# A change to a kernel

A Trainium2 kernel in raw Bass. Each change is traced through the code before it is run; then its result is given, and at the end why.

## The inputs

From the reference program:

~~~python
D_MODEL = 1024
BATCH = 1
SEQ = 256
DEPTH = 1
SSM_EXPAND = 2
SSM_D_INNER = SSM_EXPAND * D_MODEL
SSM_HEAD_DIM = 64
SSM_HEADS = SSM_D_INNER // SSM_HEAD_DIM
SSM_GROUPS = 4
SSM_STATE = 128
SSM_CONV = 4
SSM_CHUNK = 128
SSM_CONV_DIM = SSM_D_INNER + 2 * SSM_GROUPS * SSM_STATE
ATT_HEADS = 16
ATT_HEAD_DIM = 64
ATT_WIDTH = ATT_HEADS * ATT_HEAD_DIM
IDX_HEADS = 8
IDX_HEAD_DIM = 64
TOPK_MAX = 256
Q_BLOCK = 128
NEG_INF = -1e30
MEM_LEN = 256
X_HEADS = 4
X_HEAD_DIM = D_MODEL // X_HEADS
MOE_GROUPS = 4
MOE_EXPERTS_PER_GROUP = 8
MOE_EXPERTS = MOE_GROUPS * MOE_EXPERTS_PER_GROUP
MOE_TOPK = 2
MOE_HIDDEN = 512
EPS = 1e-6
IN_SPLIT_SIZES = (SSM_D_INNER, SSM_CONV_DIM, SSM_HEADS,
                  ATT_WIDTH, ATT_HEAD_DIM, ATT_HEAD_DIM,
                  IDX_HEADS * IDX_HEAD_DIM, IDX_HEAD_DIM, IDX_HEADS,
                  D_MODEL, D_MODEL)
D_IN_PROJ = sum(IN_SPLIT_SIZES)
kernel_name = "hybrid_ssd_dsa_hmoe_block"
~~~

The reference program's inputs, by name, type and shape:

~~~text
x: float32 [1, 256, 1024]
mem: float32 [1, 256, 1024]
norm_mix: float32 [1, 1024]
w_in: float32 [1, 1024, 8936]
conv_w: float32 [1, 3072, 4]
conv_b: float32 [1, 3072]
dt_bias: float32 [1, 32]
a_log: float32 [1, 32]
d_skip: float32 [1, 32]
ssm_norm: float32 [1, 2048]
w_ssm_out: float32 [1, 2048, 1024]
w_att_out: float32 [1, 1024, 1024]
w_mix_out: float32 [1, 1024, 1024]
norm_x: float32 [1, 1024]
norm_mem: float32 [1, 1024]
w_xq: float32 [1, 1024, 1024]
w_xkv: float32 [1, 1024, 2048]
w_xo: float32 [1, 1024, 1024]
norm_moe: float32 [1, 1024]
w_rg: float32 [1, 1024, 4]
b_rg: float32 [1, 4]
w_re: float32 [1, 1024, 32]
b_re: float32 [1, 32]
w_e_gate: float32 [1, 32, 1024, 512]
w_e_up: float32 [1, 32, 1024, 512]
w_e_down: float32 [1, 32, 512, 1024]
norm_final: float32 [1024]
~~~

## The kernel

This version passes the check below. Parts that the changes do not touch are left out, as marked.

~~~python
import concourse.bass as bass
from concourse import mybir
from contextlib import ExitStack
F32 = mybir.dt.float32
F32R = mybir.dt.float32r
I32 = mybir.dt.int32
ACT = mybir.ActivationFunctionType
ALU = mybir.AluOpType
AXX = mybir.AxisListType.X
P = 128
SEQ, D = 256, 1024
NT = SEQ // P
KT = D // P
EPS = 1e-6
D_INNER, N_STATE, N_GROUPS, SSM_HEADS, HEAD = 2048, 128, 4, 32, 64
# ... lines 16 to 18 left out
EXPERTS, GROUPS, PER_GROUP, HID = 32, 4, 8, 512
CAP = 64
PAIRS = EXPERTS // 2
MAX_PASSES = SEQ // CAP
# ... lines 23 to 28 left out
MOE_SLOTS = 8
# ... lines 30 to 32 left out
def hybrid_block(nc, x, mem, norm_mix, w_in, conv_w, conv_b, dt_bias, a_log, d_skip, ssm_norm,
# ... lines 34 to 36 left out
    with ctx:
        def sb(name, shape, dt=F32):
            return ctx.enter_context(nc.sbuf_tensor(name, shape, dt))
        def sem(name):
            return ctx.enter_context(nc.semaphore(name))
# ... lines 42 to 48 stand in the diff
            at[region] = base + total
            total += kb * KB
        ctx.enter_context(nc.sbuf_tensor("arena", [P, (total + 64) // 4], F32))
        def place(name, shape, region, dt=F32, skip=0):
            return nc.alloc_sbuf_tensor_at(name, shape, dt, offset=at[region] + skip)
        raw_w = place("raw_w", [P, RING, UNIT], "raw")
        lo_w = place("lo_w", [P, RING, UNIT], "raw", F32R)
        hi_w = place("hi_w", [P, HI_RING, UNIT], "hi", F32R)
        zs = place("zs", [P, 16, SEQ], "zs")
        y_hi = place("y_hi", [P, 16, SEQ], "zs", F32R)
        gates = place("gates", [P, 16, SEQ], "gates")
        xdt = place("xdt", [P, NT, D_INNER], "xdt")
        ysT = place("ysT", [P, 16, SEQ], "ys")
        y_lo = place("y_lo", [P, 16, SEQ], "ys", F32R)
        bc = place("bc", [P, 8, SEQ], "bc")
        a_hi = place("a_hi", [P, 8, SEQ], "bc", F32R)
        qT = place("qT", [P, 8, SEQ], "q")
        a_lo = place("a_lo", [P, 8, SEQ], "q", F32R)
        xres = place("xres", [P, NT, D], "x")
        u_lo = place("u_lo", [P, KT, SEQ], "x", F32R)
        u_hi = place("u_hi", [P, KT, SEQ], "u", F32R)
        outb = place("outb", [P, NT, D], "ys")
        def two_halves(name, *places):
            return [place(f"{name}_{h}", [P, 2048], region, skip=kb * KB) for h, (region, kb) in enumerate(places)]
        moe_slot = [two_halves("gate_a", ("zs", 0), ("zs", 8)), two_halves("gate_b", ("gates", 0), ("gates", 8)),
                    two_halves("up_a", ("xdt", 0), ("xdt", 8)), two_halves("up_b", ("raw", 24), ("raw", 32)),
# ... lines 75 to 89 stand in the diff
        tri = sb("tri", [P, P])
        ones = sb("ones", [P, P])
        iota64 = sb("iota64", [P, CAP])
        prm = sb("prm", [P, 448])
        wr = sb("wr", [P, KT, 36])
        st = sb("st", [P, 480])
        flat_xdt = xdt[:, :, :].rearrange("p a b -> p (a b)")
        flat_ys = ysT[:, :, :].rearrange("p a b -> p (a b)")
        flat_work = work[:, :, :].rearrange("p a b -> p (a b)")
        flat_qi = qiT[:, :, :].rearrange("p a b -> p (a b)")
# ... lines 100 to 102 left out
        kxT = flat_xdt[:, 0:2048].rearrange("p (k t) -> p k t", k=KT)
        vx = memn
        xn1 = flat_ys[:, 2048:4096].rearrange("p (i d) -> p i d", i=NT)
        qxT = flat_ys[:, 0:2048].rearrange("p (k t) -> p k t", k=KT)
        xn2 = xn1
        tT = qxT
        raw = flat_work[:, 0:3 * 260].rearrange("p (n w) -> p n w", n=3)
        cacc = flat_work[:, 780:780 + 512].rearrange("p (n w) -> p n w", n=2)
        rel = flat_work[:, 1536:1536 + 1536].rearrange("p (n w) -> p n w", n=2)
        prob = work[:, 0:4, :]
        probT = work[:, 4:6, :]
        albi = flat_qi[:, 0:768].rearrange("p (h w) -> p h w", h=2)
        seg = work[:, 0:4, :]
        mdec = work[:, 4:8, :]
        ysq = flat_work[:, 3072:3072 + 512].rearrange("p (n w) -> p n w", n=2)
        pX = flat_work[:, 0:2048].rearrange("p (n w) -> p n w", n=4)
        pXT = flat_work[:, 2048:3072].rearrange("p (n w) -> p n w", n=2)
        tr_tmp = flat_work[:, 3584:4608].rearrange("p (n w) -> p n w", n=2)
        mix_tmp = flat_work[:, 512:1024].rearrange("p (n w) -> p n w", n=2)
        rs_bc = flat_work[:, 0:256]
# ... lines 123 to 125 left out
        g_mix, g_mem, g_x, g_moe = (prm[:, 136 + 8 * i:144 + 8 * i] for i in range(4))
# ... lines 127 to 133 left out
        dA = prm[:, 384:448].rearrange("p (i h) -> p i h", i=NT)
        flat_cb = cbm[:, :, :].rearrange("p a b -> p (a b)")
        cwrow = flat_cb[0:24, 0:512]
        prow = flat_cb[0:40, 768:896]
# ... lines 138 to 154 stand in the diff
        bank = [ctx.enter_context(nc.psum_tensor(f"bank{i}", [P, 512], F32)) for i in range(8)]
        acc_bank = [[bank[0], bank[1]], [bank[6], bank[7]]]
        landed = [sem(f"landed{s}") for s in range(RING)]
        moe_landed = [[sem(f"moe_landed{s}_{h}") for h in range(2)] for s in range(MOE_SLOTS)]
        hi_done = sem("hi_done")
        lo_done = sem("lo_done")
# ... lines 161 to 176 left out
        xn_ready = sem("xn_ready")
# ... lines 178 to 203 left out
        gn_ms, gn_rstd = sem("gn_ms"), sem("gn_rstd")
        xs_ready, xmx_ready, xexp_done, xpn_ready, xpt_ready, xpt_evac, xo_ready, xo_evac = (
            sem(n) for n in ("xs_ready", "xmx_ready", "xexp_done", "xpn_ready", "xpt_ready", "xpt_evac",
                             "xo_ready", "xo_evac"))
# ... lines 208 to 215 stand in the diff
            sem(n) for n in ("moe_done", "f_ssq", "f_ms", "f_rstd", "f_out", "stored"))
        GATE, UP, DOWN = (0, 6), 2, 4
        steps = (["k", "ki", "tm0", "tm1"] + [f"qi{b}" for b in range(4)] + [f"bc{b}" for b in range(8)]
# ... lines 219 to 223 left out
        STEP = {s: n for n, s in enumerate(steps)}
# ... lines 225 to 231 left out
        def cols(w, c0, n):
            return w[0, :, c0:c0 + n].rearrange("(p t) n -> p t n", t=KT)
        def rows(w, half, c0):
            return w[0, 512 * half:512 * half + 512, c0:c0 + 512].rearrange("(t p) n -> p t n", p=P)
        units, LAST_STEP = [("kk", None, KT), ("tm", None, KT)], {"kk": "ki", "tm": "tm1"}
        for kind, w, c0, n in (("qi", w_in, C_QI, 2), ("bc", w_in, C_B, 4), ("xs", w_in, C_XS, 8), ("q", w_in, C_Q, 4),
# ... lines 238 to 240 left out
            for j in range(n):
# ... lines 242 to 251 left out
                else:
                    units.append((f"{kind}{j}", cols(w, c0 + 256 * j, 256), KT))
# ... lines 254 to 257 left out
        UN = {u[0]: n for n, u in enumerate(units)}
        PIECES = [[(0, C_K, HEAD), (HEAD, C_K, HEAD), (2 * HEAD, C_KI, HEAD), (3 * HEAD, C_KI, HEAD)],
                  [(SM_V, C_V, HEAD), (SM_WI, C_WI, IDX_HEADS), (SM_DT, C_DT, SSM_HEADS)]]
        def unit_len(n):
            return KT * TM_W if n == UN["tm"] else UNIT
# ... lines 263 to 283 left out
        def _(sp):
            def load_half(s, e, w, h):
                t = HID * D // P // w.shape[3]
                src = w[0:1, bass.ds(e, 1), :, :].rearrange("o e (p t) n -> p (o e t) n", p=P)
                sp.dma_start(moe_slot[s][h][:, :].rearrange("p (t n) -> p t n", t=t // 2),
                             src[:, t // 2 * h:t // 2 * h + t // 2, :])\
                    .then_inc(moe_landed[s][h], 16)
# ... lines 291 to 293 left out
            small_dmas = [(prow[0:24, :], conv_b[0, :].rearrange("(b p) -> b p", p=P)),
# ... lines 295 to 297 left out
                          (dtb, dt_bias[0:1, :].to_broadcast([P, SSM_HEADS])),
                          (alog, a_log[0:1, :].to_broadcast([P, SSM_HEADS])),
                          (g_mem, norm_mem[0, :].rearrange("(p t) -> p t", t=KT)),
                          (g_x, norm_x[0, :].rearrange("(p t) -> p t", t=KT)),
                          (g_moe, norm_moe[0, :].rearrange("(p t) -> p t", t=KT)),
# ... lines 303 to 309 left out
            sp.dma_start(g_mix, norm_mix[0, :].rearrange("(p t) -> p t", t=KT)).then_inc(gmix_in, 16)
# ... lines 311 to 333 left out
            def load_two(kind, pair, w, used, turns):
                for h in range(2):
                    sp.wait_ge(used, 2 * turns - 1 + h)
# ... lines 337 to 384 left out
        def _(pool):
# ... lines 386 to 437 left out
            for m in LOW_ON_POOL:
                pool.wait_ge(hi_done, m + 1)
                nc.gpsimd.tensor_tensor(lo_w[:, m % RING, :], raw_w[:, m % RING, :],
                                        hi_w[:, m % HI_RING, :].bitcast(F32), ALU.subtract).then_inc(lo_pool, 1)
# ... lines 442 to 455 left out
            pool.wait_ge(cb_done, N_GROUPS)
            pool.wait_ge(prm_ready, 2)
            for b in range(SSM_HEADS // 2):
                for a in range(2):
# ... lines 460 to 465 left out
                    nc.gpsimd.tensor_tensor(mdec[:, 2 * ((b + 1) % 2) + a, :], seg[:, 2 * (b % 2) + a, :],
                                            cbm[:, h // 8, :], ALU.mult).then_inc(m_ready, 1)
# ... lines 468 to 471 left out
        def _(act):
# ... lines 473 to 526 left out
            def evac(name, dst, scale=1.0, src=None):
# ... lines 528 to 532 left out
                nc.scalar.activation(dst, src, ACT.Copy, scale=scale).then_inc(evac_act, 1)
# ... lines 534 to 541 left out
            for name, d in (("k", kz), ("ki", kiz)):
# ... lines 543 to 545 left out
                nc.scalar.activation(d[64:128, 1, :], bank[n % 2][64:128, 0:SEQ], ACT.Copy).then_inc(evac_act, 1)
# ... lines 547 to 565 left out
            def conv_out(n):
                act.wait_ge(conv_done, n + 1)
                dst = bc[:, n, :] if n < 8 else ysT[:, n - 8, :]
                nc.scalar.activation(dst, cacc[:, n % 2, :], ACT.Silu).then_inc(conv_silu, 1)
# ... lines 570 to 590 left out
            def values_hi(b):
                act.wait_ge(pv_ready, b + 1)
                nc.scalar.activation(a_hi[:, b, :], bank[6 + b % 2][:, 0:SEQ], ACT.Copy).then_inc(pv_evac, 1)
# ... lines 594 to 614 left out
            def gated_hi(b):
                act.wait_ge(yg_ready, b + 1)
                nc.scalar.activation(y_hi[:, b, :], ysT[:, b, :], ACT.Copy, scale=sgain[:, b:b + 1])\
# ... lines 618 to 629 left out
            nc.scalar.activation(zs[:, :, :], zs[:, :, :], ACT.Silu).then_inc(zsilu, 1)
# ... lines 631 to 653 left out
            for b in range(8):
                split_hi_through(UN[f"so{b}"] + 2)
                if b >= 1:
                    act.wait_ge(mix_ready, b)
                    nc.scalar.activation(a_hi[:, b - 1, :], mix_tmp[:, (b - 1) % 2, :], ACT.Copy).then_inc(mix_hi, 1)
            act.wait_ge(mix_ready, 8)
            nc.scalar.activation(a_hi[:, 7, :], mix_tmp[:, 1, :], ACT.Copy).then_inc(mix_hi, 1)
# ... lines 661 to 673 left out
            for h in range(X_HEADS):
# ... lines 675 to 682 left out
                if h >= 1:
                    for c in range(2):
                        act.wait_ge(xo_ready, 2 * (h - 1) + c + 1)
                        nc.scalar.activation(a_hi[:, 2 * (h - 1) + c, :], bank[6 + c][:, 0:SEQ], ACT.Copy)\
                            .then_inc(xo_evac, 1)
            for c in range(2):
                act.wait_ge(xo_ready, 2 * (X_HEADS - 1) + c + 1)
                nc.scalar.activation(a_hi[:, 2 * (X_HEADS - 1) + c, :], bank[6 + c][:, 0:SEQ], ACT.Copy)\
# ... lines 691 to 696 stand in the diff
            nc.scalar.activation(rt[:, 96:98], rt[:, 96:98], ACT.Exp).then_inc(rexp_done, 1)
# ... lines 698 to 710 stand in the diff
                for c in range(2):
                    last = nc.scalar.activation(junk[:, 2 * i + c, :], acc_bank[i][c][:, :], ACT.Square,
                                                accum_out=st[:, 128 + 2 * i + c:129 + 2 * i + c])
                last.then_inc(f_ssq, 1)
# ... lines 715 to 718 left out
        def _(dve):
# ... lines 720 to 724 left out
            tt, ts_, stt = nc.vector.tensor_tensor, nc.vector.tensor_scalar, nc.vector.scalar_tensor_tensor
            group, split, split_groups = [0], [0], [0]
            def split_lo_through(n):
                while split[0] <= min(n, len(units) - 1):
# ... lines 729 to 734 left out
                    tt(lo_w[:, m % RING, 0:w], raw_w[:, m % RING, 0:w], hi_w[:, m % HI_RING, 0:w].bitcast(F32),
                       ALU.subtract).then_inc(lo_done, 1)
# ... lines 737 to 740 left out
            def norm_rows(n, src, dst):
# ... lines 742 to 746 left out
                for i in range(NT):
                    ts_(dst[:, i, :], src[:, i, :], st[:, c + 2 + i:c + 3 + i], None, ALU.mult).then_inc(xn_ready, 1)
            def columns_of(i, gain, hiT, loT, tiles=1):
                def low(i, q, g):
                    dve.wait_ge(tr_hi, g + 1)
                    blk = (slice(None), slice(4 * q, 4 * q + 4), slice(P * i, P * i + P))
                    tt(loT[blk], tr_tmp[:, g % 2, :].rearrange("p (k t) -> p k t", k=4), hiT[blk].bitcast(F32),
                       ALU.subtract).then_inc(tr_evac, 1)
                before = None
                for ii in range(i, i + tiles):
                    for q in range(2):
# ... lines 758 to 761 left out
                        ps = bank[2 + g % 2][:, :].rearrange("p (k t) -> p k t", k=4)
                        gb = gain[:, 4 * q:4 * q + 4].unsqueeze(2).to_broadcast([P, 4, P])
                        tt(tr_tmp[:, g % 2, :].rearrange("p (k t) -> p k t", k=4), ps, gb, ALU.mult)\
                            .then_inc(tr_gain, 1)
                        if before is not None:
# ... lines 767 to 770 left out
            def columns_f32(i, gain, dstT):
                for q in range(2):
                    g = group[0]
                    dve.wait_ge(tr_ready, g + 1)
                    tt(dstT[:, 4 * q:4 * q + 4, P * i:P * i + P],
                       bank[2 + g % 2][:, :].rearrange("p (k t) -> p k t", k=4),
                       gain[:, 4 * q:4 * q + 4].unsqueeze(2).to_broadcast([P, 4, P]), ALU.mult).then_inc(tr_evac, 1)
# ... lines 778 to 792 left out
            hb = dtb.unsqueeze(1).to_broadcast([P, NT, SSM_HEADS])
            link(tt(r, small_tm[:, :, SM_DT - SM_V:SM_DT - SM_V + SSM_HEADS], hb, ALU.add))
            link(ts_(dt, r, 0.0, None, ALU.max))
            stt(e1, dt, -2.0, r, ALU.mult, ALU.add).then_inc(dt_exp_in, 1)
# ... lines 797 to 829 left out
            def topk_round(i):
                lo, hi = ((0, 128), (128, 384))[i]
# ... lines 832 to 835 left out
            def cb_out(g):
                dve.wait_ge(cb_ready, g + 1)
                ps = bank[4 + g % 2]
                tt(cbm[:, g, 0:128], ps[:, 0:128], tri[:, :], ALU.mult)
                nc.vector.tensor_copy(cbm[:, g, 128:256], ps[:, 128:256])
                tt(cbm[:, g, 256:384], ps[:, 256:384], tri[:, :], ALU.mult).then_inc(cb_done, 1)
# ... lines 842 to 849 left out
            for n in range(24):
# ... lines 851 to 860 left out
                stt(cbuf, rb[:, 0:256], cw[:, 0, ch:ch + 1], cbuf, ALU.mult, ALU.add).then_inc(conv_done, 1)
# ... lines 862 to 867 left out
            for j in range(4):
# ... lines 869 to 872 left out
                if j == 1:
                    link(ts_(selm[:, :], isc[:, :], TAKEN, -1.0, ALU.is_equal, ALU.add))
                    stt(selm[:, :], selm[:, :], -NEG, caus[:, :], ALU.mult, ALU.add).then_inc(mask_ready, 1)
# ... lines 876 to 963 left out
            def att_gate(b):
# ... lines 965 to 968 left out
                tt(gates[:, 8 + b, :], bank[n % 2][:, 0:SEQ], gates[:, 8 + b, :], ALU.mult).then_inc(evac_dve, 1)
            for b in range(8):
                att_gate(b)
                if b == 1:
                    dve.wait_ge(ssq_mm, 16)
                    link(ts_(rs_bc, bank[2][:, 0:SEQ], 1.0 / D_INNER, EPS, ALU.mult, ALU.add))
# ... lines 975 to 983 left out
            for b in range(8):
# ... lines 985 to 993 left out
                tt(m, bank[n % 2][:, 0:SEQ], gates[:, b, :], ALU.mult).then_inc(evac_dve, 1)
# ... lines 995 to 997 left out
                tt(a_lo[:, b, :], m, a_hi[:, b, :].bitcast(F32), ALU.subtract).then_inc(mix_lo, 1)
            def residual_and_norm(prefix, nn, dst, between=None):
                split_lo_through(UN[f"{prefix}00"] + 2)
                for c in range(2):
                    for i in range(NT):
# ... lines 1003 to 1007 left out
                        if between is not None and c == 1 and i == 1:
                            between()
                        if c == 1:
# ... lines 1011 to 1015 left out
                            ts_(dst[:, i, :], xres[:, i, :], r, None, ALU.mult).then_inc(xn_ready, 1)
# ... lines 1017 to 1025 left out
            def cross_lo(h):
                for c in range(2):
                    b = 2 * h + c
                    dve.wait_ge(xo_evac, b + 1)
                    tt(a_lo[:, b, :], bank[6 + c][:, 0:SEQ], a_hi[:, b, :].bitcast(F32), ALU.subtract)\
# ... lines 1031 to 1046 left out
                nc.vector.tensor_copy(pXT[:, 0, 0:256], bank[2][:, 0:256])
                nc.vector.tensor_copy(pXT[:, 1, 0:256], bank[2][:, 256:512]).then_inc(xpt_evac, 1)
                if h >= 1:
                    cross_lo(h - 1)
# ... lines 1051 to 1063 stand in the diff
            glog = L[:, :, 0:4]
            gmx = rt[:, 72:74]
            ge = rt[:, 80:88].rearrange("p (i n) -> p i n", i=NT)
            dexp = rt[:, 96:98]
# ... lines 1068 to 1076 left out
            def over(v, n):
                return v.unsqueeze(2).to_broadcast([P, NT, n])
            def first_max(dst, src, rev, n, vmax):
                link(nc.vector.tensor_reduce(out=vmax, in_=src, axis=AXX, op=ALU.max))
                link(tt(dst, src, over(vmax, n), ALU.is_equal))
                link(tt(dst, dst, rev.unsqueeze(1).to_broadcast([P, NT, n]), ALU.mult))
# ... lines 1083 to 1085 left out
            tt(ge, glog, over(gmx, GROUPS), ALU.subtract).then_inc(rexp_in, 1)
            link(ts_(oh2[:, :, 0:4], oh_g, -1.0, -NEG, ALU.add, ALU.mult))
            link(tt(em.rearrange("p i (g e) -> p i g e", g=GROUPS),
                    L[:, :, 4:36].rearrange("p i (g e) -> p i g e", g=GROUPS),
                    oh2[:, :, 0:4].unsqueeze(3).to_broadcast([P, NT, GROUPS, PER_GROUP]), ALU.add))
            first_max(oh1, em, rev32, EXPERTS, v1)
            link(stt(em, oh1, 3 * NEG, em, ALU.mult, ALU.add))
            first_max(oh2, em, rev32, EXPERTS, v2)
            tt(dexp, v2, v1, ALU.subtract).then_inc(rexp_in, 1)
# ... lines 1095 to 1100 left out
            link(nc.vector.reciprocal(tmp2, tmp2))
            link(tt(v1, pg, tmp2, ALU.mult))
            link(tt(v2, v1, dexp, ALU.mult))
            link(tt(oh1, oh1, over(v1, EXPERTS), ALU.mult))
# ... lines 1105 to 1111 stand in the diff
            dve.wait_ge(rpos, 1)
            link(tt(pm, bank[5][:, 0:64].rearrange("p (i n) -> p i n", i=NT), msk, ALU.mult))
            link(ts_(pos_all[:, :, 0:EXPERTS], pm, -1.0, None, ALU.add))
            select(0)
            for k in range(1, MAX_PASSES):
                ts_(pos_all[:, :, EXPERTS * k:EXPERTS * k + EXPERTS], pm, -1.0 - CAP * k, None, ALU.add)
            link(nc.vector.tensor_reduce(out=rt[:, 500:501], in_=bank[5][:, 64:96], axis=AXX, op=ALU.max))
            link(ts_(rt[:, 501:502], rt[:, 500:501], CAP + 0.5, 1.0, ALU.is_gt, ALU.add))
            for k in range(2, MAX_PASSES):
                link(stt(rt[:, 501:502], rt[:, 500:501], CAP * k + 0.5, rt[:, 501:502], ALU.is_gt, ALU.add))
            ts_(n_it[:, 0:1], rt[:, 501:502], float(PAIRS), None, ALU.mult)
# ... lines 1123 to 1154 stand in the diff
                    .then_inc(f_ms, 1)
            dve.wait_ge(gainf_in, 16)
            for i in range(NT):
                dve.wait_ge(f_rstd, i + 1)
                for c in range(2):
                    last = stt(outb[:, i, 512 * c:512 * c + 512], acc_bank[i][c][:, :], st[:, 136 + i:137 + i],
# ... lines 1161 to 1163 left out
        def _(pe):
            mm, tp = nc.tensor.matmul, nc.tensor.transpose
# ... lines 1166 to 1169 left out
            def product(dst, left, right, first, last):
                mm(dst, left[0], right[0], start=first, stop=False)
                mm(dst, left[0], right[1], start=False, stop=False)
                return mm(dst, left[1], right[0], start=False, stop=last)
            u_parts, m_parts, a_parts, y_parts = (u_hi, u_lo), (u_hi, m_lo), (a_hi, a_lo), (y_hi, y_lo)
            def transposes_of(xn, i, split=True):
                pe.wait_ge(xn_ready, group[0] // 2 + 1)
                for q in range(2):
# ... lines 1178 to 1180 left out
                    for k in range(4):
                        last = tp(bank[2 + g % 2][:, P * k:P * k + P], xn[:, i, 4 * q + k::KT], ident[:, :])
# ... lines 1183 to 1192 left out
            def fm_step(name, w, c0, act_parts, nk=KT):
                b = bank_of(name)
                for k in range(nk):
                    last = product(b[:, 0:SEQ], [x[:, k, c0:c0 + P] for x in w], [x[:, k, :] for x in act_parts],
                                   k == 0, k == nk - 1)
                last.then_inc(proj_ready, 1)
            def tm_steps(prefix, c, act_parts, sem=None, halves=None):
                banks = {}
                for half in range(2):
                    w = use_unit(f"{prefix}{c}{half}")
                    if sem is not None:
# ... lines 1204 to 1220 left out
            for i in range(NT):
                b = bank_of(f"tm{i}")
                for k in range(KT):
                    last = product(b[:, 0:TM_W], [x[:, k, P * i:P * i + P] for x in u_parts],
                                   [x[:, k, :] for x in w], k == 0, k == KT - 1)
                last.then_inc(proj_ready, 1)
            pe.wait_ge(prm_in, 16 * N_PRM)
            for k in range(CONV_K):
                tp(bank[4][:, 24 * k:24 * k + 24], cwrow[:, k::CONV_K], ident[0:24, 0:24])
            tp(bank[4][:, 96:136], prow[:, :], ident[0:40, 0:40])
            mm(bank[5][:, 0:16], sel2[:, :], drow[:, :], start=True, stop=True).then_inc(prm_tr, 1)
            def indexer(b):
# ... lines 1233 to 1237 left out
                mm(bank[4][:, 0:256].rearrange("p (a s) -> p a s", a=2), qiT[:, b, 0:P], kiz[:, :, 0:P],
                   start=True, stop=True)
                mm(bank[5][:, :].rearrange("p (a s) -> p a s", a=2), qiT[:, b, P:SEQ], kiz[:, :, :],
# ... lines 1241 to 1253 left out
            for b in range(16):
# ... lines 1255 to 1257 left out
                if b == 3:
# ... lines 1259 to 1261 left out
                    mm(bank[6][:, 64:96], ones[:, :], dA[:, 0, :], start=True, stop=True).then_inc(acs_ready, 1)
# ... lines 1263 to 1282 left out
            def scores(b):
                wait_evac(pe, f"q{b}")
                if b == 0:
                    pe.wait_ge(cb_done, N_GROUPS)
# ... lines 1287 to 1397 left out
            def x_scores(h):
                for i in range(NT):
# ... lines 1400 to 1403 left out
                    for c in range(2):
                        last = mm(bank[4 + i][:, 0:256], qxT[:, 2 * h + c, P * i:P * i + P], kxT[:, 2 * h + c, :],
# ... lines 1406 to 1408 left out
            for h in range(X_HEADS):
# ... lines 1410 to 1414 left out
                for m in range(2):
                    for i in range(NT):
                        last = tp(bank[2][:, 256 * m + P * i:256 * m + P * i + P],
                                  pX[:, 2 * (h % 2) + i, P * m:P * m + P], ident[:, :])
                last.then_inc(xpt_ready, 1)
                pe.wait_ge(xpt_evac, h + 1)
                for c in range(2):
# ... lines 1422 to 1425 left out
                    for m in range(2):
                        f0 = 256 * h + P * c
                        last = mm(bank[6 + c][:, 0:SEQ], vx[:, m, f0:f0 + P], pXT[:, m, 0:256],
# ... lines 1429 to 1433 left out
            for i in range(NT):
                transposes_of(xn2, i, split=False)
                pe.wait_ge(tr_evac, 14 + 2 * i)
                for k in range(KT):
                    last = mm(bank[4][:, 36 * i:36 * i + 36], tT[:, k, P * i:P * i + P], wr[:, k, :],
                              start=(k == 0), stop=(k == KT - 1))
            last.then_inc(rl_ready, 1)
            wait_evac(pe, "xo11")
            def residual_sum(i, c):
                return mm(acc_bank[i][c][:, :], ident[:, :], xres[:, i, 512 * c:512 * c + 512], start=True,
                          stop=False, skip_group_check=True)
# ... lines 1445 to 1448 left out
            mm(bank[5][:, 0:32], tri[:, :], m_t[:, 0, :], start=True, stop=True)
            mm(bank[5][:, 32:64], ones[:, :], m_t[:, 0, :], start=True, stop=False)
            mm(bank[5][:, 32:64], tri[:, :], m_t[:, 1, :], start=False, stop=True)
# ... lines 1452 to 1463 stand in the diff
                        pe.wait_ge(moe_landed[slot + a][h], 16 * turns)
                    for k in range(KT // 2 * h, KT // 2 * h + KT // 2):
                        for a in range(2):
                            w = moe_slot[slot + a][h][:, :].rearrange("p (t n) -> p t n", t=KT // 2)
# ... lines 1468 to 1486 stand in the diff
                                w = moe_slot[DOWN + a][h][:, :].rearrange("p (t n) -> p t n", t=2)
# ... lines 1488 to 1528 stand in the diff
_OUTS = [((1, 256, 1024), "float32")]
def kernel(**inputs):
    import numpy as _np
# ... lines 1532 to 1540 left out
    for i, (shape, dtype) in enumerate(_OUTS):
# ... lines 1542 to 1546 left out
~~~

## The check

Each version is built for the chip and then run in the instruction-level simulator with its race detector on. The run must end, and the outputs must be finite and agree with the reference within bounds. A version can fail by a data race, a semaphore race, a deadlock, NaN or inf, wrong values, a read of memory that it has not written, or a refusal by the build. The simulator fills memory that was never written with NaN and refuses most reads of bytes that still belong to an earlier tile. The race detector takes semaphore waits and drains, with what follows from them, as order. Queue order serves between TensorE's matmuls and transposes, except in the row-tile case below; on another engine it does not order a compute instruction's write after an earlier compute instruction's read, whatever the distance. It also counts as data races, when nothing orders them, two engines on one PSUM bank and 32-partition quadrant, reads included; two matmuls from different row tiles of one tiling mode into one bank and quadrant; and two Pool instructions in which different Q7 cores both read or both write the same 16 partitions, the cores being counted from each operand's start partition. A wait on an engine's compute instruction covers its earlier compute instructions. Most reads of SBUF or PSUM bytes last written under another tensor's name are refused, padding included.

## Change 1, to the kernel above

~~~diff
--- before.py
+++ after.py
@@ -42,7 +42,7 @@
         ctx.enter_context(nc.allow_non_contiguous_dma(reason="a few small parameter vectors"))
         KB = 1024
         sizes = (("raw", 40), ("hi", 24), ("zs", 16), ("gates", 16), ("xdt", 16), ("ys", 16), ("bc", 8), ("q", 8),
-                 ("x", 8), ("u", 8), ("work", 18))
+                 ("x", 8), ("u", 8), ("work", 18), ("misc", 20))
         base = (nc.sbuf_base + 63) // 64 * 64
         at, total = {}, 0
         for region, kb in sizes:
@@ -75,15 +75,16 @@
                     two_halves("down_a", ("raw", 0), ("raw", 8)), two_halves("down_b", ("hi", 16), ("raw", 16)),
                     two_halves("gate_c", ("bc", 0), ("q", 0)), two_halves("gate_d", ("x", 0), ("u", 0))]
         moe_buf = place("moe_buf", [P, 4096], "hi")
-        cbm = sb("cbm", [P, N_GROUPS, 384])
-        qiT = sb("qiT", [P, 4, SEQ])
-        kz = sb("kz", [P, 2, SEQ])
-        kiz = sb("kiz", [P, 2, SEQ])
+        qiT = place("qiT", [P, 4, SEQ], "misc")
+        kz = place("kz", [P, 2, SEQ], "misc", skip=4 * KB)
+        kiz = place("kiz", [P, 2, SEQ], "misc", skip=6 * KB)
+        isc, selm, dist, caus = (place(n, [P, 384], "misc", skip=8 * KB + 1536 * i)
+                                 for i, n in enumerate(("isc", "selm", "dist", "caus")))
+        cbm = place("cbm", [P, N_GROUPS, 384], "misc", skip=14 * KB)
+        xn_hi = place("xn_hi", [P, NT, KT, P], "misc", F32R)
+        xn_lo = place("xn_lo", [P, NT, KT, P], "misc", F32R, skip=8 * KB)
+        comb_all = place("comb_all", [P, NT, MAX_PASSES * EXPERTS], "misc", skip=16 * KB)
         small_tm = sb("small_tm", [P, NT, TM_W])
-        isc = sb("isc", [P, 384])
-        selm = sb("selm", [P, 384])
-        dist = sb("dist", [P, 384])
-        caus = sb("caus", [P, 384])
         work = place("work", [P, 12, 384], "work")
         m_lo = place("m_lo", [P, KT, SEQ], "work", F32R, skip=6 * KB)
         ident = sb("ident", [P, P])
@@ -138,17 +139,17 @@
         sel2 = sb("sel2", [2, P])
         drow = sb("drow", [2, 16])
         n_it = sb("n_it", [P, 3], I32)
-        pos_all = sb("pos_all", [P, NT, MAX_PASSES * EXPERTS + 2])
-        comb_all = flat_cb[:, 0:NT * (MAX_PASSES * EXPERTS + 2)].rearrange("p (i n) -> p i n", i=NT)
+        pos_all = sb("pos_all", [P, NT, MAX_PASSES * EXPERTS + 4])
         bias3 = pos_all[:, 0, 0:96].rearrange("p (k h) -> p k h", k=3)
-        xg = moe_buf[:, 0:1024].rearrange("p (k j) -> p k j", k=KT)
-        yj = moe_buf[:, 1024:2048]
+        xg = place("xg", [P, KT, 4 * CAP], "ys", skip=8 * KB)
+        y_pair_hi = place("y_pair_hi", [P, 2, 512], "hi", F32R)
+        y_pair_lo = place("y_pair_lo", [P, 2, 512], "hi", F32R, skip=4 * KB)
         hs = moe_buf[:, 2048:2560]
         hh = moe_buf[:, 2560:3072]
         hT = moe_buf[:, 3072:3584].rearrange("p (k j) -> p k j", k=4)
-        S = flat_work[:, 0:256].rearrange("p (i a j) -> p i a j", i=NT, a=2)
-        Sw = flat_work[:, 256:512].rearrange("p (i a j) -> p i a j", i=NT, a=2)
-        SwT = flat_work[:, 512:768].rearrange("p (i t) -> p i t", i=NT)
+        slot_w = moe_buf[:, 3584:3586]
+        S = place("S", [P, NT, 4, CAP], "work", F32R)
+        ST = [place(f"ST{o}", [P, NT, P], "work", F32R, skip=(2 + o) * KB) for o in range(2)]
         gain_f = flat_work[:, 1024:2048]
         junk = moe_buf[:, 0:2048].rearrange("p (n w) -> p n w", n=4)
         rt = flat_work[:, 3072:4096]
@@ -208,8 +209,10 @@
         rl_ready, rexp_in, rexp_done, rmask, rpos = (
             sem(n) for n in ("rl_ready", "rexp_in", "rexp_done", "rmask", "rpos"))
         route_ready = sem("route_ready")
-        m_sel, m_gath, m_xg, m_silu, m_h, m_tr, m_ht, m_st, m_y0, m_y1, m_sw = (
-            sem("moe_" + n) for n in ("sel", "gathered", "xg", "silu", "h", "transposed", "hT", "swT", "y_act", "y_dve", "sw"))
+        m_sel, m_gath, m_xg, m_silu, m_h, m_tr, m_ht, m_ts, m_st, m_yhi, m_ylo, m_sc = (
+            sem("moe_" + n) for n in ("selected", "gathered", "xg", "silu", "h", "transposed", "hT", "slots_turned", "slots_out",
+                                      "y_hi", "y_lo", "scattered"))
+        xn_hi_done, xn_lo_done = sem("xn_hi_done"), sem("xn_lo_done")
         gate_used, up_used, down_used = sem("gate_used"), sem("up_used"), sem("down_used")
         residual_in = sem("residual_in")
         moe_done, f_ssq, f_ms, f_rstd, f_out, stored = (
@@ -691,6 +694,10 @@
                     .then_inc(xo_evac, 1)
             split_hi_through(UN["xo00"] + 2)
             norm_stats_by_tile("xo", 3, xn2)
+            for i in range(NT):
+                act.wait_ge(xn_ready, 7 + i)
+                nc.scalar.activation(xn_hi[:, i, :, :], xn2[:, i, :].rearrange("p (c k) -> p k c", k=KT), ACT.Copy)\
+                    .then_inc(xn_hi_done, 1)
             act.wait_ge(rexp_in, 1)
             nc.scalar.activation(rt[:, 80:88], rt[:, 80:88], ACT.Exp).then_inc(rexp_done, 1)
             act.wait_ge(rexp_in, 2)
@@ -698,13 +705,19 @@
             act.wait_ge(xpt_ready, X_HEADS)
             act.dma_start(gain_f, norm_final.rearrange("(o d) -> o d", o=1).to_broadcast([P, D]))\
                 .then_inc(gainf_in, 16)
+            def silu_and_y_hi(n, gates_seen):
+                act.wait_ge(gate_used, gates_seen)
+                nc.scalar.activation(hs, bank[4][:, :], ACT.Silu).then_inc(m_silu, 1)
+                act.wait_ge(down_used, 2 * n + 2)
+                for c in range(2):
+                    nc.scalar.activation(y_pair_hi[:, c, :], bank[2 + c][:, :], ACT.Copy).then_inc(m_yhi, 1)
+            silu_and_y_hi(0, 2)
+            silu_and_y_hi(1, 4)
             act.wait_ge(route_ready, 1)
-            n_iter = act.value_load(n_it[0:1, 0:1], min_val=PAIRS, max_val=PAIRS * MAX_PASSES)
-            with act.Fori(0, n_iter) as i:
-                act.wait_ge(up_used, 2 * i + 2)
-                nc.scalar.activation(hs, bank[4][:, :], ACT.Silu).then_inc(m_silu, 1)
-                act.wait_ge(down_used, 2 * i + 2)
-                nc.scalar.activation(yj[:, 0:512], bank[2][:, :], ACT.Copy).then_inc(m_y0, 1)
+            n_twice = act.value_load(n_it[0:1, 2:3], min_val=PAIRS // 2, max_val=PAIRS // 2 * MAX_PASSES)
+            with act.Fori(1, n_twice) as j:
+                for o in range(2):
+                    silu_and_y_hi(2 * j + o, 4 * j + 2 * o + 2)
             warm_sqrt()
             for i in range(NT):
                 act.wait_ge(moe_done, i + 1)
@@ -1051,13 +1064,19 @@
             cross_lo(X_HEADS - 1)
             residual_and_norm("xo", 3, xn2, lambda: columns_f32(0, g_moe, tT))
             columns_f32(1, g_moe, tT)
-            iota_b = iota64[:, :].unsqueeze(1).to_broadcast([P, 2, CAP])
-            def select(col):
+            iota_b = iota64[:, :].unsqueeze(1).to_broadcast([P, 4, CAP])
+            def select(turn):
                 for i in range(NT):
-                    pc = pos_all[:, i, bass.ds(col, 2)].unsqueeze(2).to_broadcast([P, 2, CAP])
+                    pc = pos_all[:, i, bass.ds(4 * turn, 4)].unsqueeze(2).to_broadcast([P, 4, CAP])
                     last = tt(S[:, i, :, :], iota_b, pc, ALU.is_equal)
                 last.then_inc(m_sel, 1)
+            def rows_lo(i):
+                dve.wait_ge(xn_hi_done, i + 1)
+                tt(xn_lo[:, i, :, :], xn2[:, i, :].rearrange("p (c k) -> p k c", k=KT), xn_hi[:, i, :, :].bitcast(F32),
+                   ALU.subtract).then_inc(xn_lo_done, 1)
             L = rt[:, 0:72].rearrange("p (i n) -> p i n", i=NT)
+            for i in range(NT):
+                rows_lo(i)
             dve.wait_ge(rl_ready, 1)
             link(tt(L, bank[4][:, 0:72].rearrange("p (i n) -> p i n", i=NT),
                     brt.unsqueeze(1).to_broadcast([P, NT, 36]), ALU.add))
@@ -1105,7 +1124,6 @@
             link(tt(oh2, oh2, over(v2, EXPERTS), ALU.mult))
             link(tt(cmb, oh1, oh2, ALU.add))
             nc.vector.memset(pos_all[:, :, MAX_PASSES * EXPERTS:], -1000.0)
-            nc.vector.memset(comb_all[:, :, MAX_PASSES * EXPERTS:], 0.0)
             for k in range(MAX_PASSES):
                 last = nc.vector.tensor_copy(comb_all[:, :, EXPERTS * k:EXPERTS * k + EXPERTS], cmb)
             link(last)
@@ -1123,32 +1141,43 @@
             ts_(n_it[:, 2:3], rt[:, 501:502], float(PAIRS // 2), None, ALU.mult)
             nc.vector.tensor_copy(n_it[:, 1:2], rt[:, 501:502]).then_inc(route_ready, 1)
             dve.wait_ge(route_ready, 1)
-            def gathered_out(n):
-                dve.wait_ge(m_gath, n)
-                for q in range(2):
-                    gb = g_moe[:, 4 * q:4 * q + 4].unsqueeze(2).to_broadcast([P, 4, P])
-                    last = tt(xg[:, 4 * q:4 * q + 4, :], bank[2 + q][:, :].rearrange("p (k j) -> p k j", k=4), gb,
-                              ALU.mult)
-                last.then_inc(m_xg, 1)
-            n_iter = dve.value_load(n_it[0:1, 0:1], min_val=PAIRS, max_val=PAIRS * MAX_PASSES)
-            gathered_out(1)
-            with dve.Fori(0, n_iter) as it:
-                dve.wait_ge(m_sel, it + 1)
-                for i in range(NT):
-                    cc = comb_all[:, i, bass.ds(2 * it, 2)].unsqueeze(2).to_broadcast([P, 2, CAP])
-                    last = tt(Sw[:, i, :, :], S[:, i, :, :], cc, ALU.mult)
-                last.then_inc(m_sw, 1)
-                dve.wait_ge(m_sw, it + 1)
-                select(2 * it + 2)
-                dve.wait_ge(m_silu, it + 1)
-                tt(hh, hs, bank[5][:, :], ALU.mult).then_inc(m_h, 1)
-                gathered_out(it + 2)
-                dve.wait_ge(m_tr, it + 1)
+            def gathered_out(turn):
+                for q in range(4):
+                    dve.wait_ge(m_gath, 4 * turn + q + 1)
+                    gb = g_moe[:, 2 * q:2 * q + 2].unsqueeze(2).to_broadcast([P, 2, 4 * CAP])
+                    tt(xg[:, 2 * q:2 * q + 2, :], bank[2 + q % 2][:, :].rearrange("p (k j) -> p k j", k=2), gb,
+                       ALU.mult).then_inc(m_xg, 1)
+            def slots_out(n, o, scattered=None):
+                dve.wait_ge(m_ts, n + 1)
+                if scattered is not None:
+                    dve.wait_ge(m_sc, scattered)
+                nc.vector.tensor_copy(ST[o][:, :, :], bank[2][:, 0:256].rearrange("p (i t) -> p i t", i=NT))
+                for a in range(2):
+                    last = nc.vector.tensor_copy(slot_w[64 * a:64 * a + 64, o:o + 1], bank[2][64 * a:64 * a + 64, 256 + a:257 + a])
+                last.then_inc(m_st, 1)
+            def pair_of_experts(n, o, turn, scattered):
+                slots_out(n, o, scattered)
+                if o == 1:
+                    select(turn + 1)
+                dve.wait_ge(m_st, n + 1)
+                dve.wait_ge(m_silu, n + 1)
+                dve.wait_ge(up_used, 2 * n + 2)
+                stt(hh, hs, slot_w[:, o:o + 1], bank[5][:, :], ALU.mult, ALU.mult).then_inc(m_h, 1)
+                dve.wait_ge(m_tr, n + 1)
                 nc.vector.tensor_copy(hT[:, :, :], bank[4][:, :].rearrange("p (k j) -> p k j", k=4)).then_inc(m_ht, 1)
-                nc.vector.tensor_copy(SwT[:, :, :], bank[5][:, 0:256].rearrange("p (i t) -> p i t", i=NT))\
-                    .then_inc(m_st, 1)
-                dve.wait_ge(down_used, 2 * it + 2)
-                nc.vector.tensor_copy(yj[:, 512:1024], bank[3][:, :]).then_inc(m_y1, 1)
+                if o == 1:
+                    gathered_out(turn + 1)
+                for c in range(2):
+                    dve.wait_ge(down_used, 2 * n + 2)
+                    dve.wait_ge(m_yhi, 2 * n + 1 + c)
+                    tt(y_pair_lo[:, c, :], bank[2 + c][:, :], y_pair_hi[:, c, :].bitcast(F32), ALU.subtract).then_inc(m_ylo, 1)
+            gathered_out(0)
+            pair_of_experts(0, 0, 0, None)
+            pair_of_experts(1, 1, 0, None)
+            n_twice = dve.value_load(n_it[0:1, 2:3], min_val=PAIRS // 2, max_val=PAIRS // 2 * MAX_PASSES)
+            with dve.Fori(1, n_twice) as j:
+                for o in range(2):
+                    pair_of_experts(2 * j + o, o, j, 2 * j + o - 1)
             for i in range(NT):
                 dve.wait_ge(f_ssq, i + 1)
                 inverse_mean(st[:, 136 + i:137 + i], st[:, 128 + 2 * i:129 + 2 * i], st[:, 129 + 2 * i:130 + 2 * i])\
@@ -1452,12 +1481,19 @@
             mm(bank[5][:, 64:96], ones[:, :], m_t[:, 0, :], start=True, stop=False)
             mm(bank[5][:, 64:96], ones[:, :], m_t[:, 1, :], start=False, stop=True).then_inc(rpos, 1)
             residual_sum(1, 1).then_inc(residual_in, 1)
-            def gather():
-                for k in range(KT):
-                    for i in range(NT):
-                        last = mm(bank[2 + k // 4][:, P * (k % 4):P * (k % 4) + P], xn2[:, i, k::KT],
-                                  S[:, i, :, :], start=(i == 0), stop=(i == NT - 1))
-                last.then_inc(m_gath, 1)
+            def gather(turn):
+                pe.wait_ge(m_sel, turn + 1)
+                for q in range(4):
+                    if q < 2:
+                        pe.wait_ge(m_ylo, 4 * turn)
+                    else:
+                        pe.wait_ge(m_xg, 4 * turn + q - 1)
+                    for k in (2 * q, 2 * q + 1):
+                        for i in range(NT):
+                            for part in (xn_hi, xn_lo):
+                                last = mm(bank[2 + q % 2][:, 256 * (k % 2):256 * (k % 2) + 256], part[:, i, k, :], S[:, i, :, :],
+                                          start=(i == 0 and part is xn_hi), stop=(i == NT - 1 and part is xn_lo))
+                    last.then_inc(m_gath, 1)
             def first_layer(ps, slot, turns, used):
                 for h in range(2):
                     for a in range(2):
@@ -1468,19 +1504,24 @@
                             last = mm(ps[64 * a:64 * a + 64, :], xg[:, k, CAP * a:CAP * a + CAP],
                                       w[:, k % (KT // 2), :], start=(k == 0), stop=(k == KT - 1))
                     last.then_inc(used, 1)
-            def transposes_and_down(it):
-                pe.wait_ge(m_h, it + 1)
-                for k in range(4):
-                    tp(bank[4][:, P * k:P * k + P], hh[:, k::4], ident[:, :])
-                pe.wait_ge(m_sw, it + 1)
+            def slots_turned(n, o):
                 for i in range(NT):
-                    last = tp(bank[5][:, P * i:P * i + P], Sw[:, i, :, :], ident[:, :])
-                last.then_inc(m_tr, 1)
-                pe.wait_ge(m_xg, it + 2)
-                pe.wait_ge(m_ht, it + 1)
+                    tp(bank[2][:, P * i:P * i + P], S[:, i, 2 * o:2 * o + 2, :].bitcast(F32), ident[:, :])
+                for i in range(NT):
+                    last = mm(bank[2][:, 256:258], S[:, i, 2 * o:2 * o + 2, :].bitcast(F32), comb_all[:, i, bass.ds(2 * n, 2)],
+                              start=(i == 0), stop=(i == NT - 1))
+                last.then_inc(m_ts, 1)
+            def scatter(o, i, done):
+                for c in range(2):
+                    for y in (y_pair_hi, y_pair_lo):
+                        last = mm(acc_bank[i][c][:, :], ST[o][:, i, :], y[:, c, :], start=False, stop=False,
+                                  skip_group_check=True)
+                if done is not None:
+                    last.then_inc(done, 1)
+            def second_layer(n):
                 for h in range(2):
                     for a in range(2):
-                        pe.wait_ge(moe_landed[DOWN + a][h], 16 * it + 16)
+                        pe.wait_ge(moe_landed[DOWN + a][h], 16 * n + 16)
                     for c in range(2):
                         for k in (2 * h, 2 * h + 1):
                             for a in range(2):
@@ -1488,41 +1529,45 @@
                                 last = mm(bank[2 + c][64 * a:64 * a + 64, :], hT[:, k, CAP * a:CAP * a + CAP],
                                           w[:, k % 2, 512 * c:512 * c + 512], start=(k == 0), stop=(k == 3))
                     last.then_inc(down_used, 1)
-            def scatter(n, done=None):
-                pe.wait_ge(m_y0, n)
-                pe.wait_ge(m_y1, n)
-                pe.wait_ge(m_st, n)
-                for i in range(NT):
-                    for c in range(2):
-                        last = mm(acc_bank[i][c][:, :], SwT[:, i, :], yj[:, 512 * c:512 * c + 512],
-                                  start=False, stop=False, skip_group_check=True)
-                    if done is not None:
-                        last.then_inc(done, 1)
-            def pair_of_experts(it, j, odd):
-                pe.wait_ge(m_st, it)
-                pe.wait_ge(m_xg, it + 1)
-                first_layer(bank[4], GATE[odd], j + 1, gate_used)
-                scatter(it)
-                first_layer(bank[5], UP, it + 1, up_used)
-                pe.wait_ge(m_sel, it + 2)
-                gather()
-                transposes_and_down(it)
-            pe.wait_ge(m_sel, 1)
-            gather()
-            pe.wait_ge(m_xg, 1)
-            first_layer(bank[4], GATE[0], 1, gate_used)
-            first_layer(bank[5], UP, 1, up_used)
-            pe.wait_ge(m_sel, 2)
-            gather()
-            transposes_and_down(0)
-            pair_of_experts(1, 0, 1)
+            def pair_of_experts(n, o, turn, first=False):
+                if not first:
+                    pe.wait_ge(m_ht, n)
+                if o == 0:
+                    pe.wait_ge(m_xg, 4 * turn + 4)
+                first_layer(bank[4], GATE[o], turn + 1, gate_used)
+                if not first:
+                    pe.wait_ge(m_yhi, 2 * n)
+                    pe.wait_ge(m_ylo, 2 * n)
+                slots_turned(n, o)
+                first_layer(bank[5], UP, n + 1, up_used)
+                if not first:
+                    scatter(1 - o, 0, None)
+                pe.wait_ge(m_h, n + 1)
+                for k in range(4):
+                    last = tp(bank[4][:, P * k:P * k + P], hh[:, k::4], ident[:, :])
+                last.then_inc(m_tr, 1)
+                if not first:
+                    scatter(1 - o, 1, m_sc)
+                pe.wait_ge(m_st, n + 1)
+                if o == 1:
+                    gather(turn + 1)
+                    pe.wait_ge(m_xg, 4 * turn + 8)
+                pe.wait_ge(m_ht, n + 1)
+                second_layer(n)
+            pe.wait_ge(xn_lo_done, NT)
+            gather(0)
+            pair_of_experts(0, 0, 0, True)
+            pair_of_experts(1, 1, 0)
             pe.wait_ge(route_ready, 1)
             n_iter = pe.value_load(n_it[0:1, 0:1], min_val=PAIRS, max_val=PAIRS * MAX_PASSES)
             n_twice = pe.value_load(n_it[0:1, 2:3], min_val=PAIRS // 2, max_val=PAIRS // 2 * MAX_PASSES)
             with pe.Fori(1, n_twice) as j:
-                for odd in range(2):
-                    pair_of_experts(2 * j + odd, j, odd)
-            scatter(n_iter, moe_done)
+                for o in range(2):
+                    pair_of_experts(2 * j + o, o, j)
+            pe.wait_ge(m_yhi, 2 * n_iter)
+            pe.wait_ge(m_ylo, 2 * n_iter)
+            for i in range(NT):
+                scatter(1, i, moe_done)
 _INS = ["x", "mem", "norm_mix", "w_in", "conv_w", "conv_b", "dt_bias", "a_log", "d_skip", "ssm_norm",
         "w_ssm_out", "w_att_out", "w_mix_out", "norm_x", "norm_mem", "w_xq", "w_xkv", "w_xo", "norm_moe",
         "w_rg", "b_rg", "w_re", "b_re", "w_e_gate", "w_e_up", "w_e_down", "norm_final"]
~~~

### Trace

**Step 1. Hunks in order.**
- Sizes: adds region "misc", 20 KB.
- Placement: `qiT`, `kz`, `kiz`, `isc`, `selm`, `dist`, `caus`, `cbm` move into misc; `xn_hi`, `xn_lo`, `comb_all` overlay them.
- Work buffers: `pos_all` 4 columns wider than 128; `xg` at ys+8 KB; `y_pair_hi`/`y_pair_lo` at hi+0 and hi+4 KB; `slot_w`; `S`, `ST` in work.
- Semaphores: `m_ts`, `m_yhi`, `m_ylo`, `m_sc`, `xn_hi_done`, `xn_lo_done` added; `m_y0`, `m_y1`, `m_sw` gone.
- ACT: `xn_hi` copies; `silu_and_y_hi` for n = 0 and 1, then a loop from 1 to `n_twice`.
- DVE: `select(turn)` over four experts, `rows_lo`, new `gathered_out`, `slots_out`, `pair_of_experts`; `comb_all` tail memset removed.
- PE: `gather(turn)` in four quarters on banks 2 and 3, `slots_turned`, split `scatter`, `second_layer`, new pair order, final scatters.

**Step 2. Space.** Misc holds 4+2+2+6+6 = 20 KB, exactly the separate tensors it replaces. `pos_all` grows by 2·2·4 = 16 bytes. Growth is negligible.

**Step 3. Overlays in misc and work.** `xn_hi` occupies 0–8 KB, `xn_lo` 8–16 KB, `comb_all` 16–17 KB. They do not meet each other. `S` is 2·4·64·4 = 2 KB at work+0, `ST0` is at 2–3 KB, `ST1` at 3–4 KB, and `gain_f` starts at 4 KB. These are disjoint. Other users of `flat_cb` or `flat_qi` could sit in omitted lines; no printed one is live this late.

**Step 4. Does `xg` over `xn2` lose data?** Both are ys bytes 8–16 KB. `rows_lo` waits `xn_hi_done`, so ACT's reads are done; DVE's own `xn2` reads are followed by `xn_lo_done`. PE waits `xn_lo_done` before `gather(0)`, and DVE writes `xg` only after `m_gath` 1. PE's router transposes come earlier in its queue. The chain orders the overwrite.

**Step 5. Select columns.** `select(0)` reads columns 0–3. The last trip at the maximum is j = 31, which calls `select(32)`, columns 128–131; the width is 132 and the tail holds -1000. Inside bounds. `S` is rewritten after `dve.wait_ge(m_ts, n + 1)`, which covers both the gather and the slot reads of it on PE.

**Step 6. Operands.** The slot matmul reads `S...bitcast(F32)` with fp32 `comb_all`; the gather reads F32R on both sides. `slot_w[:, o:o+1]` is a [P,1] scalar in SBUF, and `stt` has one PSUM tensor input, `bank[5]`, which the PSUM page permits. `slot_w` is written before `m_st`, and DVE waits `m_st` n+1 before using it.

**Step 7. Pair 0 by hand.** PE: `gather(0)` waits `m_sel` 1; q = 0 and 1 wait `m_ylo` 0, which passes; q = 2 waits `m_xg` 1 and q = 3 waits `m_xg` 2. `m_gath` reaches 4. DVE's `gathered_out(0)` waits 1, 2, 3, 4 and brings `m_xg` to 4. PE's pair 0 waits `m_xg` 4 and runs the gate layer (`gate_used` 2), `slots_turned` (`m_ts` 1) and the up layer (`up_used` 2). DVE's `slots_out` gives `m_st` 1; ACT's SiLU gives `m_silu` 1; DVE's `stt` gives `m_h` 1. PE transposes `hh` (`m_tr` 1), DVE gives `m_ht` 1, and `second_layer(0)` gives `down_used` 2. ACT adds two to `m_yhi` (2), and DVE's loop over c adds two to `m_ylo` (2). Pair 0 completes.

**Step 8. Pair 1 by hand (n = 1, o = 1, turn = 0).** PE waits `m_ht` 1, runs the gate layer, waits `m_yhi` 2 and `m_ylo` 2 (both met), then runs `slots_turned`, the up layer and `scatter(0, 0, None)`. It waits `m_h` 2, transposes, runs `scatter(0, 1, m_sc)` and waits `m_st` 2. Then `o == 1` calls `gather(turn + 1)`, which is `gather(1)`. `m_sel` 2 is given by DVE's `select(1)` after its `slots_out`. The next line for q = 0 is `pe.wait_ge(m_ylo, 4 * turn)` with turn = 1, so it asks for 4.

**Step 9. Can `m_ylo` reach 4 there?** Its only printed increment is in DVE's pair, one for each c, so pair 0 gave 2. The next two belong to pair 1 and sit behind `dve.wait_ge(down_used, 2 * n + 2)`, that is 4. `down_used` 3 and 4 come from PE's `second_layer(1)`, which stands after `gather(1)` in PE's queue. DVE is moreover held before that, in `gathered_out(1)`, by `m_gath` 5, which the same gather's q = 0 must raise. ACT waits `down_used` 4 as well. PE waits on DVE, and DVE on PE, with no other source for either count.

**Step 10. Is the index perhaps right for another turn?** At the entry of `gather(T)` for T ≥ 1, 2T−1 pairs have finished, which gives 4T−2 increments; the wait asks 4T. It is two short at every turn, and `gather(0)` alone passes. The value disagrees too with the pair's own wait `m_ylo, 2 * n`, which for n = 2T−1 is 4T−2. The wait is unreachable whatever the routing, because pair 1 lies outside the dynamic loop.

**Step 11. Remaining places.** In pair 1, `slots_out` takes no `m_sc` wait, but it writes `ST1`, not yet read. `ST0` at n = 2 waits `m_sc` 1, given in pair 1. ACT's `gate_used` counts 2, 4, 4j+2o+2 agree with two increments per pair. `hs` of n+1 is written only after a gate layer that waited `m_ht`, hence after the `stt`.

**Step 12. The tail.** `junk` is still `moe_buf[:, 0:2048]`; for i = 0 ACT writes its first 1024 floats, now exactly the bytes of `y_pair_hi`. `moe_done` 1 is raised after `scatter(1, 0, moe_done)`, while `scatter(1, 1, moe_done)` still reads `y_pair_hi`. Nothing orders that write after that read, which is a race, but it lies beyond the point where PE stops.

**Step 13. Weighing.** Two faults stand. The wait for `m_ylo` 4 in `gather(1)` is certain on every schedule and comes in the second pair. The `junk` race would need the kernel to reach its end. Nothing printed before pair 1 shows a race or an illegal operand. The forecast is a deadlock, with PE held at `m_ylo` 4, DVE at `m_gath` 5 and ACT at `down_used` 4.

Verdict before the run: it deadlocks (chance of passing: 2 in 100).

### Result

The version deadlocked.

~~~text
DeadlockException: Deadlock detected!
simulate(): machine quiescent with 46 timeline(s) still parked — deadlock:
  core 0 I-1831: parked on SemWait { wait: SyncWait { sync_type: semaphore, id: 224, ant_name: Some("down_used"), wait_mode: sem_ge_imm, wait_value: Some(4), wait_reg: None }, receive_overhead_ns: 8 }
  core 0 I-3247: parked on SemWait { wait: SyncWait { sync_type: semaphore, id: 209, ant_name: Some("moe_gathered"), wait_mode: sem_ge_imm, wait_value: Some(5), wait_reg: None }, receive_overhead_ns: 7 }
  core 0 I-395: parked on SemWait { wait: SyncWait { sync_type: semaphore, id: 224, ant_name: Some("down_used"), wait_mode: sem_ge_reg, wait_value: None, wait_reg: Some("SP_tmp_358") }, receive_overhead_ns: 0 }
  core 0 I-7376: parked on SemWait { wait: SyncWait { sync_type: semaphore, id: 218, ant_name: Some("moe_y_lo"), wait_mode: sem_ge_imm, wait_value: Some(4), wait_reg: None }, receive_overhead_ns: 29 }
[cut]
~~~

## Trying a fix

Steps 8 to 10 found it: PE's `moe_y_lo` 4, DVE's `moe_gathered` 5 and ACT's `down_used` 4 match; the message is cut. The wait is dropped because pair n already waited `m_ylo` 2n and `m_st`. Step 12's race needs squares written off `y_pair_hi`.

~~~diff
--- before.py
+++ after.py
@@ -723,5 +723,6 @@
                 act.wait_ge(moe_done, i + 1)
                 for c in range(2):
-                    last = nc.scalar.activation(junk[:, 2 * i + c, :], acc_bank[i][c][:, :], ACT.Square,
+                    sq = 2048 + 512 * (2 * i + c)
+                    last = nc.scalar.activation(moe_buf[:, sq:sq + 512], acc_bank[i][c][:, :], ACT.Square,
                                                 accum_out=st[:, 128 + 2 * i + c:129 + 2 * i + c])
                 last.then_inc(f_ssq, 1)
@@ -1485,7 +1486,5 @@
                 pe.wait_ge(m_sel, turn + 1)
                 for q in range(4):
-                    if q < 2:
-                        pe.wait_ge(m_ylo, 4 * turn)
-                    else:
+                    if q >= 2:
                         pe.wait_ge(m_xg, 4 * turn + q - 1)
                     for k in (2 * q, 2 * q + 1):
~~~

`gather(1)` now starts after `m_sel` 2; banks 2 and 3 are free because `m_yhi` 2, `m_ylo` 2 and `m_st` 2 were awaited. The squares fill `moe_buf` floats 2048 to 4095, whose `hs`, `hh`, `hT` and `slot_w` accesses all precede `moe_done` 1. The new order through the dynamic loop and tail is untested, and left-out weight-load lines could hide another fault; the traced counts agree, so passing is more likely than not. Chance of passing: 77 in 100.

The patched version gave wrong values.

~~~text
output 0 (1, 256, 1024): relative error 9.088e-01 (under 2e-2 is asked for); farthest at (0, 49, 905): -28.77959442138672 for 31.92974853515625
~~~

### A second try, on top of the first

The run ends, so the deadlock is gone; it hid a second fault, wrong values: relative error 9.088e-01, farthest -28.78 for 31.93 at (0, 49, 905). The change widens `xg` to `4 * CAP` columns: `gather(turn)` fills them from `S` for experts 4·turn to 4·turn + 3. Pair n = 2·turn + o therefore owns columns 128·o to 128·o + 127. Yet `first_layer` still reads `CAP * a:CAP * a + CAP`, columns 0 to 127, for both pairs. Odd pairs run rows of the even pair through their own weights, while `slots_turned` and `scatter` use `2 * o:2 * o + 2`, so those results return to other tokens. The repair must give `first_layer` the pair's parity, for gate and up alike. `hT`, `hh` and the `y_pair` tiles hold one pair, so their `CAP * a` slices are right.

~~~diff
--- before.py
+++ after.py
@@ -1494,5 +1494,5 @@
                                           start=(i == 0 and part is xn_hi), stop=(i == NT - 1 and part is xn_lo))
                     last.then_inc(m_gath, 1)
-            def first_layer(ps, slot, turns, used):
+            def first_layer(ps, slot, turns, used, o):
                 for h in range(2):
                     for a in range(2):
@@ -1501,5 +1501,5 @@
                         for a in range(2):
                             w = moe_slot[slot + a][h][:, :].rearrange("p (t n) -> p t n", t=KT // 2)
-                            last = mm(ps[64 * a:64 * a + 64, :], xg[:, k, CAP * a:CAP * a + CAP],
+                            last = mm(ps[64 * a:64 * a + 64, :], xg[:, k, CAP * (2 * o + a):CAP * (2 * o + a) + CAP],
                                       w[:, k % (KT // 2), :], start=(k == 0), stop=(k == KT - 1))
                     last.then_inc(used, 1)
@@ -1534,10 +1534,10 @@
                 if o == 0:
                     pe.wait_ge(m_xg, 4 * turn + 4)
-                first_layer(bank[4], GATE[o], turn + 1, gate_used)
+                first_layer(bank[4], GATE[o], turn + 1, gate_used, o)
                 if not first:
                     pe.wait_ge(m_yhi, 2 * n)
                     pe.wait_ge(m_ylo, 2 * n)
                 slots_turned(n, o)
-                first_layer(bank[5], UP, n + 1, up_used)
+                first_layer(bank[5], UP, n + 1, up_used, o)
                 if not first:
                     scatter(1 - o, 0, None)
~~~

Each pair now multiplies the rows that its own slots selected, and `ST` and `slot_w` refer to the same experts. The largest slice ends at 64·3 + 64 = 256, the width of `xg`. The semaphore counts stay as they are, and both layers of an odd pair still precede `gather(turn + 1)` in PE's queue, so the reads come before the overwrite. A further value fault could remain, but the gather, slot-weight and scatter indices agree when recounted. Chance of passing: 92 in 100.

The patched version passed the check.

The runs confirm the removed wait and the parity of `first_layer`: first the deadlock went, then the wrong values. The patch cures both and gives up no part of the change; the patched version was not run on a chip. The hunk that moves the squares was not tested alone, so the race of step 12 is not proven by a run. With it, no printed line uses `junk` any more. The second try's account is loose in two places: only `slots_turned` is indexed by `2 * o:2 * o + 2`, while `scatter` reads the `ST[o]` copied from its result; and of the tiles named there only `hT` is sliced by `CAP * a`.

## Why change 1 failed

The first rule comes from the code: a wait is met only if enough increments can arrive without anything that the waiting engine has queued after it. Before the change, `scatter(it)` waited for the previous pair's copies out of banks 2 and 3, in TensorE's queue ahead of `gather()`. The changed pair still waits `m_yhi` and `m_ylo` at `2 * n`, and `m_st` covers bank 2, so the gather's own wait had nothing to add.

The second rule is that a buffer shared by several pairs has to be read with the pair's own offset. Before the change, `xg` held one pair and was refilled for each, so `CAP * a` was right for all. With four experts in `xg`, both the gate and the up layer need the parity.

A chip would hang as well, since the counts are unreachable by program order alone. It was not run there.

The trace in hindsight. The forecast of a deadlock was right and its cause is the real one. Steps 8 and 9 decided it, and step 10's 4T−2 recounts correctly.

Step 13 is false: "Two faults stand". There are three. The trace did not follow the columns of `xg` into `first_layer`; the first try missed them too, and its run then gave the wrong values.

The race of step 12, over `junk` and `y_pair_hi`, was never seen in a run: the failing version stopped before it, and the first try had already moved the squares. Step 3 rested partly on omitted lines.

To carry over. When a loop body is regrouped so that a helper runs in the middle of a pair, count the increments that can arrive without anything queued after that call, not those of the whole turn. When a buffer widens to hold several pairs, check that every reader of a single pair indexes that pair's part of it.
